# Two mixed layers: attention, feed-forward, memory, state-space and latent-attention branches

A Trainium2 kernel in Tile, and a series of changes to it. Each change is traced through the code, then its result is given.

The kernel walks a static `plan` of matmul groups; it loads each weight piece into `raw` on the sync queue, splits it unit by unit into high and low F32R parts `wh` and `wl` on ScalarE and VectorE, and issues three matmuls per k-tile (for each row half in a `tm` group) into PSUM banks of tag `b`. Splits run `LEAD` units ahead of their matmuls, and a group's `evac` moves its banks into 2 KiB tiles of tag `u`, which also hold the residual stream `X`, the transposed features and the large temporaries. Side work such as heads, norms and the state-space groups is written as generators in a `Lane` or as `later` entries, and is emitted between units by a tick count. A `Feat` lookup calls `pump` until the wanted k-tile exists, so a reader is never emitted ahead of its producer. Each engine takes its work in the emitted order, and slots of a tag are given at first write.

## The inputs

The reference program's inputs, by name, type and shape:

~~~text
x: float32 [1, 256, 2048]
p: float32 [1, 1, 256, 256]
w_in: float32 [1, 2048, 10240]
w_sb_out: float32 [1, 1024, 2048]
w_ca_out: float32 [1, 1024, 2048]
w_mix_out: float32 [1, 2048, 2048]
rel_bias: float32 [1, 8, 192]
g_mix: float32 [1, 2048]
g_ffn: float32 [1, 2048]
g_ple: float32 [1, 2048]
g_final: float32 [2048]
w_ffn_in: float32 [1, 2048, 11264]
w_ffn_out: float32 [1, 5632, 2048]
w_ple_in: float32 [1, 256, 2048]
w_ple_gate: float32 [1, 2048, 2048]
mem_2: float32 [1, 256, 2048]
positions_2: int32 [1, 256]
mem_norm_w_2: float32 [2048]
norm0_w_2: float32 [2048]
w_in0_2: float32 [2048, 10272]
sc_conv_w_2: float32 [3, 1024]
ssd_conv_w_2: float32 [4, 3072]
ssd_conv_b_2: float32 [3072]
ssd_dt_bias_2: float32 [32]
ssd_a_log_2: float32 [32]
ssd_d_2: float32 [32]
ssd_norm_w_2: float32 [2048]
mem_k0_2: float32 [2048, 512]
mem_v0_2: float32 [2048, 512]
w_out0_2: float32 [3584, 2048]
norm1_w_2: float32 [2048]
w_in1_2: float32 [2048, 4416]
mla_q_norm_w_2: float32 [768]
mla_kv_norm_w_2: float32 [512]
mla_w_uq_2: float32 [768, 3072]
mla_w_ukv_2: float32 [512, 4096]
mem_k1_2: float32 [2048, 512]
mem_v1_2: float32 [2048, 512]
w_out1_2: float32 [2560, 2048]
final_norm_w_2: float32 [2048]
~~~

## The kernel

This version passes the check below. Parts that the changes do not touch are left out, as marked.

~~~python
import heapq
from collections import deque
import concourse.bass as bass
import concourse.tile as tile
from concourse import mybir
from concourse.masks import make_identity
F32 = mybir.dt.float32
F32R = mybir.dt.float32r
BF16 = mybir.dt.bfloat16
I32 = mybir.dt.int32
AF = mybir.ActivationFunctionType
ALU = mybir.AluOpType
AX = mybir.AxisListType
P = 128
S = 256
D = 2048
EPS = 1e-6
NEG = -1e30
N_UNITS = 62
LEAD = 4
W_BUFS = 6
DH = 128
TWO_PI = 6.283185307179586
VEC = {}
_off = 0
# ... lines 26 to 32 left out
NV = _off
class Piece:
    def __init__(self, ap, kts, nc, split="k"):
        self.ap, self.kts, self.nk, self.nc, self.split = ap, kts, len(kts), nc, split
        self.raw = None
    def units(self):
        if self.split == "k":
            if self.nk == 1:
# ... lines 41 to 46 left out
    def __init__(self, mode, x, pieces, evac):
        self.mode, self.x, self.pieces, self.evac = mode, x, pieces, evac
class Unit:
    def __init__(self, group, gi, pi, piece, box, first, last):
        self.group, self.gi, self.pi, self.piece, self.box = group, gi, pi, piece, box
        self.first, self.last = first, last
        self.wh = self.wl = None
def tile_model(tc, A):
    nc = tc.nc
    from contextlib import ExitStack
    with ExitStack() as ctx:
        sb = ctx.enter_context(tc.tile_pool(name="sb", bufs=1))
        pp = ctx.enter_context(tc.tile_pool(name="pp", bufs=8, space=bass.MemoryType.PSUM))
        ctx.enter_context(tc.manual_schedule())
        _model(tc, nc, sb, pp, A)
def _model(tc, nc, sb, pp, A):
    counter = [0]
    def nm(p):
        counter[0] += 1
        return f"{p}{counter[0]}"
    def unit(shape=(P, 512), dt=F32):
        return sb.tile(list(shape), dt, name=nm("u"), tag="u", bufs=N_UNITS)
    def small(n=2):
        return sb.tile([P, 32], F32, name=nm("s"), tag="s", bufs=40)[:, :n]
    def keep(shape, dt, name):
        return sb.tile(list(shape), dt, name=name, tag=name, bufs=1)
    def bank():
        return pp.tile([P, 512], F32, name=nm("b"), tag="b")
    table = [None]
    def act(out, in_, func, scale=1.0, bias=0.0, accum=None):
        if func in (AF.Exp, AF.Ln):
            if table[0] != "E":
                nc.scalar.preload_act_table_set("natural_log_exp_and_others")
                table[0] = "E"
        elif func in (AF.Silu, AF.Sigmoid, AF.Sin):
            table[0] = func
        kw = {}
        if accum is not None:
            kw["accum_out"] = accum
        nc.scalar.activation(out=out, in_=in_, func=func, scale=scale, bias=bias, **kw)
    def copy(out, in_, scale=1.0):
        act(out, in_, AF.Copy, scale=scale)
    def tt(out, a, b, op):
        nc.vector.tensor_tensor(out=out, in0=a, in1=b, op=op)
    def stt(out, a, scalar, b, op0, op1):
        nc.vector.scalar_tensor_tensor(out=out, in0=a, scalar=scalar, in1=b, op0=op0, op1=op1)
    def tsc(out, a, s1, s2, op0, op1=None):
        if op1 is None:
            nc.vector.tensor_scalar(out=out, in0=a, scalar1=s1, scalar2=None, op0=op0)
        else:
            nc.vector.tensor_scalar(out=out, in0=a, scalar1=s1, scalar2=s2, op0=op0, op1=op1)
    def mm(out, lhsT, rhs, start=True, stop=True):
        nc.tensor.matmul(out=out, lhsT=lhsT, rhs=rhs, start=start, stop=stop)
    now = [0]
    seq = [0]
    due = []
    def later(d, fn):
        seq[0] += 1
        heapq.heappush(due, (now[0] + d, seq[0], fn))
    class Lane:
        def __init__(self, width):
            self.width, self.active, self.wait = width, 0, deque()
        def add(self, gen):
            self.wait.append(gen)
            self.fill()
        def fill(self):
            while self.active < self.width and self.wait:
                self.active += 1
                g = self.wait.popleft()
                later(1, lambda g=g: self.step(g))
        def step(self, g):
            try:
                d = next(g)
            except StopIteration:
                self.active -= 1
                self.fill()
                return
            later(d, lambda: self.step(g))
    def run_due():
        while due and due[0][0] <= now[0]:
            heapq.heappop(due)[2]()
    def pump():
        assert due, "nothing left to emit"
        heapq.heappop(due)[2]()
    def tick():
        now[0] += 1
        run_due()
    ident = keep([P, P], F32, "ident")
    make_identity(nc, ident)
    triu = keep([P, P], F32, "triu")
    nc.gpsimd.memset(triu, 1.0)
    nc.gpsimd.affine_select(out=triu, in_=triu, compare_op=ALU.is_ge, fill=0.0, base=0, pattern=[[1, P]], channel_multiplier=-1)
    slow = keep([P, P], F32, "slow")
    nc.gpsimd.memset(slow, 1.0)
    nc.gpsimd.affine_select(out=slow, in_=slow, compare_op=ALU.is_gt, fill=0.0, base=0, pattern=[[-1, P]], channel_multiplier=1)
    ones = keep([P, P], F32, "ones")
    nc.gpsimd.memset(ones, 1.0)
    identb = keep([P, P], BF16, "identb")
    nc.vector.tensor_copy(out=identb, in_=ident)
    mneg = keep([P, P], BF16, "mneg")
    nc.gpsimd.memset(mneg, 0.0)
    nc.gpsimd.affine_select(out=mneg, in_=mneg, compare_op=ALU.is_ge, fill=NEG, base=0, pattern=[[-1, P]], channel_multiplier=1)
    perm = keep([P, P], F32, "perm")
    for b in range(4):
        nc.gpsimd.tensor_copy(out=perm[:, 32 * b : 32 * b + 32], in_=ident[:, 32 * (b ^ 1) : 32 * (b ^ 1) + 32])
    vec = keep([P, NV], F32, "vec")
    nc.gpsimd.dma_start(out=vec, in_=A["vecs"])
    def v(name, i=0, n=1):
        return vec[:, VEC[name] + i : VEC[name] + i + n]
    X = [[unit() for _ in range(2)] for _ in range(4)]
    def load_x(c):
        for t in range(2):
            nc.sync.dma_start(out=X[c][t], in_=A["x"][t * P : (t + 1) * P, c * 512 : (c + 1) * 512])
    def rsqrt_small(ms, n, scale):
        vv = small(n)
        tsc(vv, ms, scale, EPS, ALU.mult, ALU.add)
        r0 = small(n)
        act(r0, vv, AF.Ln)
        act(r0, r0, AF.Exp, scale=-0.5)
        q = small(n)
        tt(q, r0, r0, ALU.mult)
        tt(q, q, vv, ALU.mult)
        tsc(q, q, -0.5, 1.5, ALU.mult, ALU.add)
        r = small(n)
        tt(r, r0, q, ALU.mult)
        return r
    def square_sum(src, acc, scale=1.0):
        scr = unit()
        n = src.shape[-1]
        act(scr[:, :n], src, AF.Square, scale=scale, accum=acc)
    def split(dst_h, dst_l, src):
        copy(dst_h, src)
        tt(dst_l, src, dst_h.bitcast(F32), ALU.subtract)
    def split_scaled(dst_h, dst_l, src, sc):
        copy(dst_h, src, scale=sc)
        stt(dst_l, src, sc, dst_h.bitcast(F32), ALU.mult, ALU.subtract)
    class Feat:
        def __init__(self):
            self.t = {}
        def pair(self, j):
            return unit((P, 2, 256), F32R), unit((P, 2, 256), F32R)
        def put(self, kt, h, l):
            self.t[kt] = (h, l)
        def __getitem__(self, kt):
            while kt not in self.t:
                pump()
            return self.t[kt]
    def transpose_tm(dst, kt0, srcs, gname=None, goff=0, npair=2):
        for j in range(npair):
            b = bank()
            for m in range(2):
                for t in range(2):
                    nc.tensor.transpose(
                        out=b[:, m * 256 + t * P : m * 256 + (t + 1) * P],
                        in_=srcs[t][:, (2 * j + m) * P : (2 * j + m + 1) * P],
                        identity=ident,
                    )
            h, l = dst.pair(0)
            if gname is None:
                split(h.rearrange("p a b -> p (a b)"), l.rearrange("p a b -> p (a b)"), b)
            else:
                for m in range(2):
                    split_scaled(h[:, m, :], l[:, m, :], b[:, m * 256 : (m + 1) * 256], v(gname, goff + 2 * j + m))
            for m in range(2):
                dst.put(kt0 + 2 * j + m, h[:, m, :], l[:, m, :])
    class Norm:
        def __init__(self, gname):
            self.gname = gname
            self.h = Feat()
            self.acc = small(8)
            self.r = self.rbc = None
        def column(self, c, delay):
            for t in range(2):
                square_sum(X[c][t], self.acc[:, t * 4 + c : t * 4 + c + 1])
            if self.gname is not None and delay is not None:
                later(delay, lambda: transpose_tm(self.h, 4 * c, X[c], self.gname, 4 * c))
            if c == 3:
                self.finish()
# ... lines 225 to 232 left out
        def spread(self):
            self.rbc = spread_rows(self.r)
        def get_rbc(self):
            while self.rbc is None:
                pump()
            return self.rbc
# ... lines 239 to 246 left out
    def x_add(c, t, src):
        tt(X[c][t], X[c][t], src, ALU.add)
    plan = []
    def tm_group(x, aps, ktl, ncol, evac):
        plan.append(Group("tm", x, [Piece(a, k, ncol) for a, k in zip(aps, ktl)], evac))
    def fm_pair(x, aps, nk, mcol, evac):
        ks = list(range(nk))
        plan.append(Group("fm", x, [Piece(a, ks, mcol, "k" if mcol == P else "c") for a in aps], evac))
    def fours(n):
        return [list(range(i, min(i + 4, n))) for i in range(0, n, 4)]
    n_mix, n_ffn, n_ple = Norm("g_mix"), Norm("g_ffn"), Norm("g_ple")
    n_0, n_1, n_f = Norm("norm0"), Norm("norm1"), Norm(None)
    attn = Lane(2)
    def head_out(dst, j, m, yp, gate=None):
        if m == 0 or (j not in dst.open):
            dst.open[j] = dst.pair(j)
        h, l = dst.open[j]
        if gate is None:
            split(h[:, m, :], l[:, m, :], yp)
        else:
            y = unit()
            tt(y[:, :256], yp, gate, ALU.mult)
            split(h[:, m, :], l[:, m, :], y[:, :256])
        dst.put(2 * j + m, h[:, m, :], l[:, m, :])
    y_sb, y_ca = Feat(), Feat()
    y_sb.open, y_ca.open = {}, {}
    def pv(a, v0, v1):
        yp = bank()
        mm(yp[:, :256], v0, a[:, :256], True, False)
        mm(yp[:, P:256], v1, a[:, 256:384], False, True)
        return yp[:, :256]
    def sb_head(h, q, k, v0, v1):
# ... lines 279 to 293 left out
        def past(t):
            for o in (0, 256):
                nc.gpsimd.affine_select(
                    out=t[:, o : o + P], in_=t[:, o : o + P], compare_op=ALU.is_gt, fill=0.0, base=0,
                    pattern=[[1, P]], channel_multiplier=-1,
                )
# ... lines 300 to 333 left out
    def ca_head(h, q, k, v0, v1):
# ... lines 335 to 349 left out
        head_out(y_ca, h // 2, h % 2, pv(pt, v0, v1))
    def v_evac(store, g, nrm):
        def f(ps):
            for t in range(2):
                o = unit()
                copy(o, ps[t], scale=nrm.r[:, t : t + 1])
                store[g, t] = o
        return f
    def branch(pre, head, scale_q):
# ... lines 359 to 362 left out
        for j in range(4):
            def ev(ps, j=j, what=0):
                o = unit()
                if (what == 0) == scale_q:
                    tt(o, ps, n_mix.get_rbc(), ALU.mult)
                else:
                    copy(o, ps)
                if what == 0:
                    qs[j] = o
                    return
                for m in range(2):
                    h = 2 * j + m
                    sl = slice((h % 4) * P, (h % 4 + 1) * P)
                    attn.add(head(h, qs[j][:, m * 256 : (m + 1) * 256], o[:, m * 256 : (m + 1) * 256],
                                  vs[h // 4, 0][:, sl], vs[h // 4, 1][:, sl]))
            fm_pair(n_mix.h, [A[f"q_{pre}"][2 * j + m] for m in range(2)], 16, P, ev)
            fm_pair(n_mix.h, [A[f"k_{pre}"][2 * j + m] for m in range(2)], 16, P, lambda ps, ev=ev: ev(ps, what=1))
    branch("sb", sb_head, True)
    branch("ca", ca_head, False)
    gates = {}
    for g in range(8):
        def ev(ps, g=g):
            for t in range(2):
                o = unit()
                copy(o, ps[t], scale=n_mix.r[:, t : t + 1])
                gates[g, t] = o
        tm_group(n_mix.h, [A["gate"][g, i] for i in range(4)], fours(16), 512, ev)
    merged = Feat()
    part = {}
    for c in range(4):
        def ev_sb(ps, c=c):
            for t in range(2):
                a = gates[c, t]
                act(a, a, AF.Sigmoid)
                tt(a, a, ps[t], ALU.mult)
                part[c, t] = a
        def ev_ca(ps, c=c):
            for t in range(2):
                b = gates[4 + c, t]
                act(b, b, AF.Sigmoid)
                tt(b, b, ps[t], ALU.mult)
                tt(part[c, t], part[c, t], b, ALU.add)
            later(2, lambda: transpose_tm(merged, 4 * c, [part[c, 0], part[c, 1]]))
        tm_group(y_sb, [A["sb_out"][c, i] for i in range(2)], fours(8), 512, ev_sb)
        tm_group(y_ca, [A["ca_out"][c, i] for i in range(2)], fours(8), 512, ev_ca)
    def resid(nrm, c):
        def f(ps):
            for t in range(2):
                x_add(c, t, ps[t])
            nrm.column(c, 2)
        return f
    for c in range(4):
        tm_group(merged, [A["mix_out"][c, i] for i in range(4)], fours(16), 512, resid(n_ffn, c))
    base = 0
    for part_i, ng in enumerate((6, 5)):
        hid = Feat()
        for g in range(ng):
            gg = base + g
            sg = {}
            def ev_g(ps, sg=sg):
                for t in range(2):
                    o = unit()
                    act(o, ps[t], AF.Silu, scale=n_ffn.r[:, t : t + 1])
                    sg[t] = o
            def ev_u(ps, sg=sg, hid=hid, g=g):
                for t in range(2):
                    stt(sg[t], ps[t], n_ffn.r[:, t : t + 1], sg[t], ALU.mult, ALU.mult)
                later(2, lambda: transpose_tm(hid, 4 * g, [sg[0], sg[1]]))
            tm_group(n_ffn.h, [A["ffn_in"][gg, i] for i in range(4)], fours(16), 512, ev_g)
            tm_group(n_ffn.h, [A["ffn_in"][11 + gg, i] for i in range(4)], fours(16), 512, ev_u)
        for c in range(4):
            if part_i == 0:
                def ev(ps, c=c):
                    for t in range(2):
                        x_add(c, t, ps[t])
            else:
                ev = resid(n_ple, c)
            tm_group(hid, [A["ffn_out"][c, base + i] for i in range(ng)], fours(4 * ng), 512, ev)
        base += ng
    memn = Feat()
    MX = {}
    def mem_gen():
        for c in range(4):
            for t in range(2):
                MX[c, t] = unit()
                nc.gpsimd.dma_start(out=MX[c, t], in_=A["mem"][t * P : (t + 1) * P, c * 512 : (c + 1) * 512])
        yield 4
        acc = small(8)
        for c in range(4):
            for t in range(2):
                square_sum(MX[c, t], acc[:, t * 4 + c : t * 4 + c + 1])
        ms = small(2)
        nc.vector.tensor_reduce(out=ms, in_=acc.rearrange("p (t c) -> p t c", t=2), op=ALU.add, axis=AX.X)
        r = rsqrt_small(ms, 2, 1.0 / D)
        yield 1
        for c in range(4):
            for t in range(2):
                copy(MX[c, t], MX[c, t], scale=r[:, t : t + 1])
            yield 1
            transpose_tm(memn, 4 * c, [MX[c, 0], MX[c, 1]], "memnorm", 4 * c)
            yield 1
        MX.clear()
    pf = Feat()
    def p_load():
        t = unit((P, 2, 256))
        nc.gpsimd.dma_start(out=t, in_=A["p"])
        h, l = pf.pair(0)
        split(h.rearrange("p a b -> p (a b)"), l.rearrange("p a b -> p (a b)"), t.rearrange("p a b -> p (a b)"))
        for m in range(2):
            pf.put(m, h[:, m, :], l[:, m, :])
    n_mid = Norm(None)
    def mid_gen():
        gm = {}
        for c in range(4):
            gm[c] = unit()
            nc.gpsimd.dma_start(out=gm[c], in_=A["g_mid"][c * 512 : (c + 1) * 512].partition_broadcast(P))
        yield 2
        for c in range(4):
            for t in range(2):
                stt(X[c][t], X[c][t], n_mid.r[:, t : t + 1], gm[c], ALU.mult, ALU.mult)
            n_0.column(c, 2)
            yield 1
    side = Lane(1)
    for c in range(4):
        sg = {}
        def ev_g(ps, sg=sg, c=c):
            if c == 0:
                side.add(mem_gen())
            for t in range(2):
                o = unit()
                act(o, ps[t], AF.Sigmoid, scale=n_ple.r[:, t : t + 1])
                sg[t] = o
        def ev_p(ps, sg=sg, c=c):
            for t in range(2):
                tt(sg[t], sg[t], ps[t], ALU.mult)
                x_add(c, t, sg[t])
            n_mid.column(c, 1)
            if c == 3:
                side.add(mid_gen())
        tm_group(n_ple.h, [A["ple_gate"][c, i] for i in range(4)], fours(16), 512, ev_g)
        tm_group(pf, [A["ple_in"][c, 0]], [[0, 1]], 512, ev_p)
    if "x1" in A:
        def dump():
            for c in range(4):
                for t in range(2):
                    nc.gpsimd.dma_start(out=A["x1"][t * P : (t + 1) * P, c * 512 : (c + 1) * 512], in_=X[c][t])
        n_1.dump = dump
    mk, mv = {}, {}
    for l in range(2):
        for j in range(2):
            def ev(ps, l=l, j=j):
                o = unit()
                copy(o, ps)
                for m in range(2):
                    mk[l, 2 * j + m] = o[:, m * 256 : (m + 1) * 256]
            fm_pair(memn, [A[f"mem_k{l}"][2 * j + m] for m in range(2)], 16, P, ev)
        def ev(ps, l=l):
            for t in range(2):
                o = unit()
                copy(o, ps[t])
                mv[l, t] = o
        tm_group(memn, [A[f"mem_v{l}"][0, i] for i in range(4)], fours(16), 512, ev)
    def mem_head(l, h, q, gate, nrm, dst, jt):
        zp = bank()
        for t in range(2):
# ... lines 528 to 537 left out
        copy(pt, tp)
        yield 2
        yp = bank()
        for kt in range(2):
            mm(yp[:, :256], mv[l, kt][:, h * P : (h + 1) * P], pt[:, kt * 256 : (kt + 1) * 256], kt == 0, kt == 1)
        head_out(dst, jt, h % 2, yp[:, :256], gate)
    def mem_branch(l, nrm, qap, zap, dst, kt0):
        qs, zs = {}, {}
        for j in range(2):
            def evq(ps, j=j):
                o = unit()
                copy(o, ps)
                qs[j] = o
            fm_pair(nrm.h, [qap[2 * j + m] for m in range(2)], 16, P, evq)
        for j in range(2):
            def evz(ps, j=j):
                o = unit()
                tt(o, ps, nrm.get_rbc(), ALU.mult)
                act(o, o, AF.Silu)
                zs[j] = o
                for m in range(2):
                    h = 2 * j + m
                    sl = slice(m * 256, (m + 1) * 256)
                    attn.add(mem_head(l, h, qs[j][:, sl], zs[j][:, sl], nrm, dst, kt0 // 2 + j))
            fm_pair(nrm.h, [zap[2 * j + m] for m in range(2)], 16, P, evz)
    ycat = Feat()
    ycat.open = {}
# ... lines 565 to 570 left out
    nc.vector.tensor_copy(out=slowr, in_=slow)
    dte = keep([P, 32], F32, "dte")
    ea = keep([P, 32], F32, "ea")
    def ev_dt(ps):
# ... lines 575 to 601 left out
    def conv_pair(ps, m0):
        u = unit((P, 2, 256))
        tt(u.rearrange("p a b -> p (a b)"), ps, n_0.get_rbc(), ALU.mult)
        o = unit((P, 2, 256))
        for m in range(2):
            w0 = (m0 + m) * 4
            tsc(o[:, m, :], u[:, m, :], v("ssdw", w0 + 3), None, ALU.mult)
            for d in range(1, 4):
                stt(o[:, m, d:], u[:, m, : 256 - d], v("ssdw", w0 + 3 - d), o[:, m, d:], ALU.mult, ALU.add)
        return o
    def conv_act(o, m0):
        for m in range(2):
            act(o[:, m, :], o[:, m, :], AF.Silu, bias=v("convb", m0 + m))
    bcf = {}
    bmt = [None]
    cbm = {}
    def cb_gen():
        tp = bank()
        for g in range(4):
            nc.tensor.transpose(out=tp[:, g * P : (g + 1) * P], in_=bcf[g // 2][:, g % 2, :P], identity=ident)
        bmt[0] = unit()
        copy(bmt[0], tp)
        for j in range(2):
            b = bank()
            for m in range(2):
                for c in range(2):
                    sl = slice(c * P, (c + 1) * P)
                    mm(b[:, (2 * m + c) * P : (2 * m + c + 1) * P], bcf[j][:, m, sl], bcf[2 + j][:, m, sl])
            o = unit((P, 4, P))
            tt(o, b.rearrange("p (a b) -> p a b", a=4), triu.unsqueeze(1).to_broadcast([P, 4, P]), ALU.mult)
            for m in range(2):
                for c in range(2):
                    cbm[2 * j + m, c] = o[:, 2 * m + c, :]
        yield 1
    for j in range(4):
        def ev(ps, j=j):
            o = conv_pair(ps, 16 + 2 * j)
            conv_act(o, 16 + 2 * j)
            bcf[j] = o
            if j == 3:
                ssd.add(cb_gen())
        fm_pair(n_0.h, [A["xbc"][16 + 2 * j + m] for m in range(2)], 16, P, ev)
    ssd = Lane(1)
    mem_branch(0, n_0, A["mq0"], A["mz0"], ycat, 24)
    def ssd_group(g, xs, z):
        hs = slice(8 * g, 8 * g + 8)
        def wide(a):
            return a.rearrange("p (h d) -> p h d", h=8)
        def bc(a):
            return a.unsqueeze(2).to_broadcast([P, 8, 64])
        xdt, y = [], []
        for c in range(2):
            tp = bank()
            for m in range(4):
                nc.tensor.transpose(out=tp[:, m * P : (m + 1) * P], in_=xs[m // 2][:, m % 2, c * P : (c + 1) * P], identity=ident)
            xd, yd = unit(), unit()
            tt(wide(xd), wide(tp), bc(dt[:, c, hs]), ALU.mult)
            tt(wide(yd), wide(tp), bc(v("ssd_d", 8 * g, 8)), ALU.mult)
            xdt.append(xd)
            y.append(yd)
        xe = unit()
        tt(wide(xe), wide(xdt[0]), bc(dte[:, hs]), ALU.mult)
        yield 2
        sp = bank()
        mm(sp, bmt[0][:, g * P : (g + 1) * P], xe)
        st = unit()
        copy(st, sp)
        for c in range(2):
            dec = []
            for hf in range(2):
                hh = slice(8 * g + 4 * hf, 8 * g + 4 * hf + 4)
                ar = bank()
                ws = []
                for q in range(2):
                    w = unit((P, 4, P), F32R)
                    nc.gpsimd.tensor_tensor(
                        out=w, in0=triu.unsqueeze(1).to_broadcast([P, 4, P]),
                        in1=dtas[:, q, c, hh].unsqueeze(2).to_broadcast([P, 4, P]), op=ALU.mult)
                    ws.append(w)
                yield 2
                for q in range(2):
                    mm(ar, slowr, ws[q].rearrange("p a b -> p (a b)"), q == 0, q == 1)
                d = unit((P, 4, P))
                act(d.rearrange("p a b -> p (a b)"), ar, AF.Exp)
                tt(d, d, cbm[g, c].unsqueeze(1).to_broadcast([P, 4, P]), ALU.mult)
                dec.append(d)
                yield 2
            yb = bank()
            for i in range(8):
                mm(yb[:, i * 64 : (i + 1) * 64], dec[i // 4][:, i % 4, :], xdt[c][:, i * 64 : (i + 1) * 64])
            tt(y[c], y[c], yb, ALU.add)
            if c:
                ob = bank()
                mm(ob, bcf[2 + g // 2][:, g % 2, P:], st)
                o = unit()
                tt(wide(o), wide(ob), bc(ea[:, hs]), ALU.mult)
                tt(y[c], y[c], o, ALU.add)
            tt(y[c], y[c], z[c], ALU.mult)
            s = small(1)
            square_sum(y[c], s)
            r = rsqrt_small(s, 1, 1.0 / 512)
            tsc(y[c], y[c], r, None, ALU.mult)
            yield 2
        transpose_tm(ycat, 8 + 4 * g, y, "ssdnorm", 4 * g)
    for g in range(4):
        st = {"z": {}, "x": {}}
        def ev_z(ps, st=st):
            for t in range(2):
                o = unit()
                act(o, ps[t], AF.Silu, scale=n_0.r[:, t : t + 1])
                st["z"][t] = o
        tm_group(n_0.h, [A["ssd_z"][g, i] for i in range(4)], fours(16), 512, ev_z)
        for j in range(2):
            def ev_x(ps, st=st, j=j, g=g):
                st["x"][j] = conv_pair(ps, 4 * g + 2 * j)
                if j == 1:
                    for i in range(2):
                        conv_act(st["x"][i], 4 * g + 2 * i)
                    ssd.add(ssd_group(g, st["x"], st["z"]))
            fm_pair(n_0.h, [A["xbc"][4 * g + 2 * j + m] for m in range(2)], 16, P, ev_x)
    for c in range(2):
        st = {}
        def ev_c(ps, st=st):
            for t in range(2):
                o = unit()
                copy(o, ps[t], scale=n_0.r[:, t : t + 1])
                st["u", t] = o
        def ev_v(ps, st=st, c=c):
            for t in range(2):
                stt(st["u", t], ps[t], n_0.r[:, t : t + 1], st["u", t], ALU.mult, ALU.mult)
            def conv():
                for j in range(2):
                    b = bank()
# ... lines 735 to 739 left out
                    for m in range(2):
                        w0 = (4 * c + 2 * j + m) * 3
                        copy(o[:, m, :], b[:, m * 256 : (m + 1) * 256], scale=v("scw", w0 + 2))
                        for d in range(1, 3):
                            stt(o[:, m, d:], b[:, m * 256 : (m + 1) * 256 - d], v("scw", w0 + 2 - d), o[:, m, d:], ALU.mult, ALU.add)
                    st["o", j] = o
            later(2, conv)
        def ev_z(ps, st=st):
            for t in range(2):
                o = unit()
                act(o, ps[t], AF.Silu, scale=n_0.r[:, t : t + 1])
                st["w", t] = o
        def ev_b(ps, st=st, c=c):
            for t in range(2):
                stt(st["w", t], ps[t], n_0.r[:, t : t + 1], st["w", t], ALU.mult, ALU.mult)
            def fin():
                for j in range(2):
                    b = bank()
# ... lines 758 to 761 left out
                    o = st["o", j].rearrange("p a b -> p (a b)")
                    tt(o, o, b, ALU.mult)
                    h, l = ycat.pair(0)
                    split(h.rearrange("p a b -> p (a b)"), l.rearrange("p a b -> p (a b)"), o)
                    for m in range(2):
                        ycat.put(4 * c + 2 * j + m, h[:, m, :], l[:, m, :])
            later(2, fin)
        for nme, ev in (("c", ev_c), ("v", ev_v), ("z", ev_z), ("b", ev_b)):
            tm_group(n_0.h, [A[f"sc_{nme}"][c, i] for i in range(4)], fours(16), 512, ev)
    def dump_feat(f, n, name):
        for kt in range(n):
            h, l = f[kt]
            o = unit()
            tt(o[:, :256], h.bitcast(F32), l.bitcast(F32), ALU.add)
            nc.gpsimd.dma_start(out=A[name][kt], in_=o[:, :256])
    order = (6, 2, 3, 4, 5, 0, 1)
    for c in range(4):
        ks = fours(28)
        tm_group(ycat, [A["out0"][c, i] for i in order], [ks[i] for i in order], 512, resid(n_1, c))
    if "y0" in A:
        e0 = plan[-4].evac
        def ev(ps):
            e0(ps)
            dump_feat(ycat, 28, "y0")
        plan[-4].evac = ev
    cos2, sin2 = unit(), unit()
    def rope_tables():
        pi = unit((P, 256), I32)
        nc.gpsimd.dma_start(out=pi, in_=A["pos"].partition_broadcast(P))
        yield 4
        i1 = 0.159149169921875
        import numpy as np
        full = 1.0 / TWO_PI
        m = int(round(full * 2.0**14))
        i1 = m / 2.0**14
        m2 = int(round((full - i1) * 2.0**27))
        i2 = m2 / 2.0**27
        i3 = float(np.float32(full - i1 - i2))
        assert abs(m) < 4096 and abs(m2) < 4096
        RM = 12582912.0
        ang = unit((P, 256))
        nc.vector.tensor_copy(out=ang, in_=pi)
        tsc(ang, ang, v("inv"), None, ALU.mult)
        ah = unit((P, 256), F32R)
        nc.vector.tensor_copy(out=ah, in_=ang)
        ah = ah.bitcast(F32)
        al = unit((P, 256))
        tt(al, ang, ah, ALU.subtract)
        yield 1
        acc, p, t = unit((P, 256)), unit((P, 256)), unit((P, 256))
        def minus_frac(out, p):
            tsc(t, p, RM, None, ALU.add)
            stt(out, t, RM, p, ALU.subtract, ALU.subtract)
        tsc(p, ah, i1, None, ALU.mult)
        minus_frac(acc, p)
        for src, k in ((ah, i2), (al, i1)):
            tsc(p, src, k, None, ALU.mult)
            minus_frac(p, p)
            tt(acc, acc, p, ALU.add)
            yield 1
        tsc(p, al, i2, None, ALU.mult)
        tt(acc, acc, p, ALU.subtract)
        tsc(p, ang, i3, None, ALU.mult)
        tt(acc, acc, p, ALU.subtract)
        yield 1
        for shift, dst in ((-0.25, cos2), (0.0, sin2)):
            if shift:
                tsc(p, acc, shift, None, ALU.add)
            else:
                nc.vector.tensor_copy(out=p, in_=acc)
            minus_frac(p, p)
            tsc(p, p, 0.49999997, -0.49999997, ALU.min, ALU.max)
            act(dst[:, :256], p, AF.Sin, scale=TWO_PI)
            yield 1
        tsc(sin2[:, :256], sin2[:, :256], v("sign"), None, ALU.mult)
        for d in (cos2, sin2):
            nc.vector.tensor_copy(out=d[:, 256:], in_=d[:, :256])
        tables[0] = True
# ... lines 840 to 842 left out
    nr = {}
    def lat_evac(which, col, n, last):
        def f(ps):
            if (which, "acc") not in lat:
                lat[which, "acc"] = small(4)
            acc = lat[which, "acc"]
            src = []
            for t in range(2):
                o = unit()
                copy(o[:, :n], ps[t][:, :n], scale=n_1.r[:, t : t + 1])
                k = t * 2 + (1 if col else 0)
                square_sum(o[:, :n], acc[:, k : k + 1])
                src.append(o)
            later(2, lambda: transpose_tm(cqkv[which], col // P, src, which + "norm", col // P, npair=n // 256))
            if last:
                ms = small(2)
                a2 = acc.rearrange("p (t c) -> p t c", t=2)
                if which == "q":
                    nc.vector.tensor_reduce(out=ms, in_=a2, op=ALU.add, axis=AX.X)
                else:
                    nc.vector.tensor_copy(out=ms, in_=a2[:, :, 0])
                nr[which] = rsqrt_small(ms, 2, 1.0 / (768 if which == "q" else 512))
                if which == "q":
                    nr["qs"] = small(2)
                    tsc(nr["qs"], nr["q"], 192.0 ** -0.5, None, ALU.mult)
                else:
                    later(2, lambda: nr.__setitem__("kvbc", spread_rows(nr["kv"])))
# ... lines 870 to 884 left out
    def ev_kr(ps):
        a = unit()
        tt(a[:, :256], ps[:, :256], n_1.get_rbc()[:, :256], ALU.mult)
        def fin():
            o = roped(a, 256)
            k2 = unit((P, 2, 256))
            nc.gpsimd.memset(k2, 0.0)
            nc.vector.tensor_copy(out=k2[0:64, 0, :], in_=o[0:64, :256])
            nc.vector.tensor_copy(out=k2[64:128, 1, :], in_=o[64:128, :256])
            krs[0] = k2
        later(2, fin)
    fm_pair(n_1.h, [A["kr"]], 16, P, ev_kr)
    ycat1 = Feat()
    ycat1.open = {}
    zc = {}
    for j in range(8):
        def ev(ps, j=j):
            o = unit()
            tt(o, ps, n_1.get_rbc(), ALU.mult)
            act(o, o, AF.Silu)
            for m in range(2):
                zc[2 * j + m] = o[:, m * 256 : (m + 1) * 256]
        fm_pair(n_1.h, [A["zc"][2 * j + m] for m in range(2)], 16, P, ev)
    mem_branch(1, n_1, A["mq1"], A["mz1"], ycat1, 16)
    mla = Lane(2)
    def mla_head(h, qn, qr, kn, v0, v1):
        k2 = krs[0][:, h % 2, :]
        zp = bank()
        mm(zp[:, :P], qn[:, :P], kn[:, :P], True, False)
        mm(zp[:, :P], qr[:, :P], k2[:, :P], False, False)
        mm(zp[:, :P], identb, mneg, False, True)
        mm(zp[:, P:384], qn[:, P:], kn, True, False)
        mm(zp[:, P:384], qr[:, P:], k2, False, False)
        mm(zp[:, 256:384], identb, mneg, False, True)
        pr = unit()
        softmax_rows(zp, P, nr["qs"], pr[:, :384])
# ... lines 921 to 924 left out
    for j in range(4):
        st = {}
        def ev_n(ps, st=st, i=0):
            o = unit()
            copy(o, ps)
            st["qn", i] = o
        def ev_r(ps, st=st):
            a = unit()
            copy(a, ps)
            def fin():
                st["qr"] = roped(a, 512)
            later(1, fin)
# ... lines 937 to 961 left out
    def gf_load():
        for c in range(4):
            gfin[c] = unit()
            nc.gpsimd.dma_start(out=gfin[c], in_=A["g_last"][c * 512 : (c + 1) * 512].partition_broadcast(P))
    order1 = (0, 1, 2, 4, 3)
    for c in range(4):
        ks = fours(20)
        def ev(ps, c=c):
            if c == 0:
                gf_load()
            resid(n_f, c)(ps)
            if c < 3:
                def pre():
                    for t in range(2):
                        tt(X[c][t], X[c][t], gfin[c], ALU.mult)
                later(4, pre)
            else:
                for t in range(2):
                    tt(X[3][t], X[3][t], gfin[3], ALU.mult)
        tm_group(ycat1, [A["out1"][c, i] for i in order1], [ks[i] for i in order1], 512, ev)
    if "y1" in A:
        e1 = plan[-4].evac
        def ev(ps):
            e1(ps)
            dump_feat(ycat1, 20, "y1")
        plan[-4].evac = ev
    for c in range(4):
        later(2 * c, lambda c=c: transpose_tm(n_mix.h, 4 * c, X[c], "g_mix", 4 * c))
        later(2 * c + 1, lambda c=c: n_mix.column(c, None))
    starts = {"p": False}
    units = []
    for gi, g in enumerate(plan):
        for pi, pc in enumerate(g.pieces):
            us = pc.units()
            for ui, box in enumerate(us):
                units.append(Unit(g, gi, pi, pc, box, pi == 0 and ui == 0, pi == len(g.pieces) - 1 and ui == len(us) - 1))
    pieces = [pc for g in plan for pc in g.pieces]
    nxt_piece = [0]
    nxt_split = [0]
    def load_piece():
        pc = pieces[nxt_piece[0]]
        nxt_piece[0] += 1
        if nxt_piece[0] <= 4:
            load_x(nxt_piece[0] - 1)
        pc.raw = sb.tile([P, 2048], F32, name=nm("raw"), tag="raw", bufs=3)
        nc.sync.dma_start(out=pc.raw[:, : pc.nk * pc.nc], in_=pc.ap)
    def split_unit():
        u = units[nxt_split[0]]
        nxt_split[0] += 1
        pc = u.piece
        while pc.raw is None:
            load_piece()
        k0, k1, c0, c1 = u.box
        nk, ncol = k1 - k0, c1 - c0
        n = nk * ncol
        wh = sb.tile([P, 1024], F32R, name=nm("wh"), tag="wh", bufs=W_BUFS)
        wl = sb.tile([P, 1024], F32R, name=nm("wl"), tag="wl", bufs=W_BUFS)
        if ncol == pc.nc:
            src, dh, dl = pc.raw[:, k0 * ncol : k1 * ncol], wh[:, :n], wl[:, :n]
        else:
            src = pc.raw[:, : pc.nk * pc.nc].rearrange("p (k c) -> p k c", k=pc.nk)[:, :, c0:c1]
            dh, dl = (w[:, :n].rearrange("p (k c) -> p k c", k=nk) for w in (wh, wl))
        copy(dh, src)
        tt(dl, src, dh.bitcast(F32), ALU.subtract)
        u.wh = wh[:, :n].rearrange("p (k c) -> p k c", k=nk)
        u.wl = wl[:, :n].rearrange("p (k c) -> p k c", k=nk)
    psums = None
    for ui, u in enumerate(units):
        while nxt_split[0] < min(ui + LEAD + 1, len(units)):
            split_unit()
        while nxt_piece[0] < len(pieces) and nxt_piece[0] <= pieces_index(units, nxt_split[0]) + 2:
            load_piece()
        g = u.group
        if u.group.x is pf and not starts["p"]:
            starts["p"] = True
            p_load()
        if g.evac.__name__ == "ev_dt" and u.first:
            side.add(rope_tables())
        k0, k1, c0, c1 = u.box
        if g.mode == "tm":
            if u.first:
                psums = [bank(), bank()]
            xs = [g.x[u.piece.kts[k0 + i]] for i in range(k1 - k0)]
            for t in range(2):
                o = psums[t][:, : u.piece.nc]
                for i, (xh, xl) in enumerate(xs):
                    fst = u.first and i == 0
                    lst = u.last and i == k1 - k0 - 1
                    mm(o, xh[:, t * P : (t + 1) * P], u.wh[:, i, :], fst, False)
                    mm(o, xh[:, t * P : (t + 1) * P], u.wl[:, i, :], False, False)
                    mm(o, xl[:, t * P : (t + 1) * P], u.wh[:, i, :], False, lst)
        else:
            if u.first:
                psums = bank()
            if u.piece.split == "k":
                m = u.pi
                st, en = k0 == 0, k1 == u.piece.nk
            else:
                m = 0 if c0 == 0 else 1
                st = en = True
            o = psums[:, m * 256 : (m + 1) * 256]
            n = k1 - k0
            for i in range(n):
                xh, xl = g.x[u.piece.kts[k0 + i]]
                mm(o, u.wh[:, i, :], xh, st and i == 0, False)
                mm(o, u.wh[:, i, :], xl, False, False)
# ... lines 1068 to 1074 left out
    for c in range(4):
        for t in range(2):
# ... lines 1077 to 1080 left out
            (nc.sync if t == 0 else nc.scalar).dma_start(
                out=A["out"][t * P : (t + 1) * P, c * 512 : (c + 1) * 512], in_=X[c][t])
def pieces_index(units, i):
    cache = pieces_index.__dict__
    if cache.get("of") is not units:
        idx, n, last = [], -1, None
        for u in units:
            if u.piece is not last:
                n += 1
                last = u.piece
            idx.append(n)
        cache["of"], cache["idx"] = units, idx
    idx = cache["idx"]
    return idx[min(i, len(idx) - 1)]
def _layout(inp):
    import numpy as np
    c = np.ascontiguousarray
    def tm(w, kp=4, n=512):
        k, cols = w.shape
        return c(w.reshape(k // (kp * P), kp, P, cols // n, n).transpose(3, 0, 2, 1, 4)).reshape(cols // n, k // (kp * P), P, kp * n)
    def fm(w, m=P):
        k, cols = w.shape
        return c(w.reshape(k // P, P, cols // m, m).transpose(2, 1, 0, 3)).reshape(cols // m, P, (k // P) * m)
    def col(a):
        return np.asarray(a).reshape(-1, P).T
# ... lines 1106 to 1144 left out
    vecs = {
# ... lines 1146 to 1151 left out
        "inv": np.tile(np.power(10000.0, -np.arange(32) / 32.0).astype(np.float32), 4)[:, None],
        "sign": np.tile(np.repeat(np.array([-1.0, 1.0], np.float32), 32), 2)[:, None],
# ... lines 1154 to 1158 left out
def kernel(**inputs):
# ... lines 1160 to 1163 left out
    aps = {
        k: nc.dram_tensor(f"in_{k}", a.shape, mybir.dt.from_np(a.dtype), kind="ExternalInput").ap()
        for k, a in arrays.items()
    }
    aps["out"] = nc.dram_tensor("out", (S, D), F32, kind="ExternalOutput").ap()
# ... lines 1169 to 1173 left out
~~~

## The check

Each version is built for the chip and then run in the instruction-level simulator with its race detector on. The run must end, and the outputs must be finite and agree with the reference within bounds. A version can fail by a data race (a PSUM bank conflict among them), a semaphore race, a deadlock, NaN or inf, wrong values, a read of memory that it has not written, or a refusal by the build. The simulator fills memory that was never written with NaN and refuses most reads of bytes that still belong to an earlier tile. Tile gives a tile its slot at its first write; tiles of one tag take their slots in the order in which the code first writes them, while other ready work may be reordered; a deadlock over slots is found when the kernel is built.

## Change 1, to the kernel above

~~~diff
--- before.py
+++ after.py
@@ -150,7 +150,7 @@
     for b in range(4):
         nc.gpsimd.tensor_copy(out=perm[:, 32 * b : 32 * b + 32], in_=ident[:, 32 * (b ^ 1) : 32 * (b ^ 1) + 32])
     vec = keep([P, NV], F32, "vec")
-    nc.gpsimd.dma_start(out=vec, in_=A["vecs"])
+    nc.sync.dma_start(out=vec, in_=A["vecs"])
     def v(name, i=0, n=1):
         return vec[:, VEC[name] + i : VEC[name] + i + n]
     X = [[unit() for _ in range(2)] for _ in range(4)]
@@ -257,6 +257,8 @@
     n_mix, n_ffn, n_ple = Norm("g_mix"), Norm("g_ffn"), Norm("g_ple")
     n_0, n_1, n_f = Norm("norm0"), Norm("norm1"), Norm(None)
     attn = Lane(2)
+    side = Lane(1)
+    ssd = Lane(1)
     def head_out(dst, j, m, yp, gate=None):
         if m == 0 or (j not in dst.open):
             dst.open[j] = dst.pair(j)
@@ -386,6 +388,9 @@
                 o = unit()
                 copy(o, ps[t], scale=n_mix.r[:, t : t + 1])
                 gates[g, t] = o
+                if g == 7:
+                    for q in range(8):
+                        later(q + 1, lambda q=q, t=t: act(gates[q, t], gates[q, t], AF.Sigmoid))
         tm_group(n_mix.h, [A["gate"][g, i] for i in range(4)], fours(16), 512, ev)
     merged = Feat()
     part = {}
~~~

The change loads `vec` from the sync queue, creates the `side` and `ssd` lanes earlier as well, and schedules deferred Sigmoid calls on all `gates` tiles once the last gate group is evacuated. Two things are to be checked: whether every `gates` tile passes through Sigmoid exactly once before it is multiplied, and whether each deferred Sigmoid is emitted before `ev_sb` or `ev_ca` uses that tile.

For `g == 7`, `ev` queues `act(gates[q, t], gates[q, t], AF.Sigmoid)` for q from 0 to 7 in each of its two passes over `t`: sixteen in-place calls, one per `gates` tile. The diff leaves `act(a, a, AF.Sigmoid)` in `ev_sb`, on `gates[c, t]`, and `act(b, b, AF.Sigmoid)` in `ev_ca`, on `gates[4 + c, t]`. Over c from 0 to 3 those are sixteen more calls on the same tiles. Every tile gets Sigmoid twice.

The deferred calls have delays of 1 to 8 ticks. A `sb_out` or `ca_out` group has two pieces 2048 wide, and `wh` holds 1024 columns, so four units pass before each evacuation. At a tick per unit, q = 0 is emitted at 1 before `ev_sb` at 4, and q = 4 at 5 before `ev_ca` at 8.

The multiplies therefore read sigmoid(sigmoid(x)), which lies between 0.5 and 0.731 where the gate should span 0 to 1. `part`, `merged` and the residual `X` take wrong values from there on.

Verdict: it gives wrong values.

Result: the version gave wrong values.

~~~text
output 0 (1, 256, 2048): relative error 1.130e+00 (under 2e-2 is asked for); farthest at (0, 59, 436): 3.005436658859253 for -2.9727587699890137
~~~

## Change 2, to the kernel above

~~~diff
--- before.py
+++ after.py
@@ -409,7 +409,7 @@
         def f(ps):
             for t in range(2):
                 x_add(c, t, ps[t])
-            nrm.column(c, 2)
+            nrm.column(c, 1)
         return f
     for c in range(4):
         tm_group(merged, [A["mix_out"][c, i] for i in range(4)], fours(16), 512, resid(n_ffn, c))
@@ -427,7 +427,7 @@
             def ev_u(ps, sg=sg, hid=hid, g=g):
                 for t in range(2):
                     stt(sg[t], ps[t], n_ffn.r[:, t : t + 1], sg[t], ALU.mult, ALU.mult)
-                later(2, lambda: transpose_tm(hid, 4 * g, [sg[0], sg[1]]))
+                later(1, lambda: transpose_tm(hid, 4 * g, [sg[0], sg[1]]))
             tm_group(n_ffn.h, [A["ffn_in"][gg, i] for i in range(4)], fours(16), 512, ev_g)
             tm_group(n_ffn.h, [A["ffn_in"][11 + gg, i] for i in range(4)], fours(16), 512, ev_u)
         for c in range(4):
~~~

The change shortens from two ticks to one the delay before `transpose_tm` runs on the columns that `resid` updates and on the `sg` tiles from `ev_u`. Two things are to be checked: whether each earlier transpose is still emitted after the last write of the `X[c]` or `sg` tiles it reads, and whether its `b` banks and `u` slots can be freed by work already emitted.

`resid` emits both `x_add(c, t, ps[t])` calls before `nrm.column(c, 1)`, and `ev_u` emits both `stt` writes of `sg[t]` before its `later(1, ...)`. A queued entry runs only from a subsequent `tick` or `pump`, so the transposes still stand after these writes in the emitted order, and the tracked dependency makes TensorE wait for them. The next writer of `X[c]` is a later group's evacuation, and `sg` has no further writer.

`transpose_tm` takes two banks per call, and the `split` or `split_scaled` that reads each is emitted right behind it. With two `psums` just evacuated and two for the next group, six of eight are in use.

For slots, the feed-forward groups need 8 `X`, 16 of `n_ffn.h`, 24 of `hid` and 2 `sg`: 50. Under `out0` there are 8 `X`, `cos2`, `sin2`, 4 `mk` and `mv`, 28 of `ycat` and 12 of `n_1.h`: 54, plus two `scr`. The transposes of c = 3 follow the last read of `ycat`. The delay enters neither count, and 62 slots cover both.

Verdict: it passes the check.

Result: the version passed the check.

## Change 3, to the kernel above

~~~diff
--- before.py
+++ after.py
@@ -743,7 +743,7 @@
                         for d in range(1, 3):
                             stt(o[:, m, d:], b[:, m * 256 : (m + 1) * 256 - d], v("scw", w0 + 2 - d), o[:, m, d:], ALU.mult, ALU.add)
                     st["o", j] = o
-            later(2, conv)
+            later(1, conv)
         def ev_z(ps, st=st):
             for t in range(2):
                 o = unit()
@@ -765,7 +765,7 @@
                     split(h.rearrange("p a b -> p (a b)"), l.rearrange("p a b -> p (a b)"), o)
                     for m in range(2):
                         ycat.put(4 * c + 2 * j + m, h[:, m, :], l[:, m, :])
-            later(2, fin)
+            later(1, fin)
         for nme, ev in (("c", ev_c), ("v", ev_v), ("z", ev_z), ("b", ev_b)):
             tm_group(n_0.h, [A[f"sc_{nme}"][c, i] for i in range(4)], fours(16), 512, ev)
     def dump_feat(f, n, name):
~~~

The change shortens from two ticks to one the delay before `conv` runs after `ev_v` and before `fin` runs after `ev_b`. Two things are to be checked: whether `conv` has filled `st["o", j]` for both values of `j` before `fin` reads it, and whether the `b` banks and `u` slots both take at the earlier tick can be freed by work already emitted.

`ev_v` queues `conv`, and `ev_b` queues `fin` after the whole "z" and "b" groups. `due` is a heap on due time and then sequence number, so `conv` is popped first even under `pump`. Its loop over `range(2)` ends each pass with `st["o", j] = o`, so both entries exist when `fin` reads them; `st` is fresh for each c.

Both functions take one `b` bank per pass, and the copies, `stt` or `tt` that read it are emitted in the same call. For slots, count a tick per unit. The first `conv` meets `ssd_group` 2 after its last `d`: 30 for `X`, `cos2`, `sin2`, `n_0.h`, layer-1 `mk` and `mv`, 12 of `ycat`, 3 for `bcf[3]`, `cbm` and `bmt`, 4 for group 3's `z` and `x`, 7 for group 2, 2 `st["u", t]`. Two `o` make 60.

The first `fin` meets group 3 after its first `yb`: 30, 16 of `ycat`, 4 for `o` and `w`, 2, and 5 for the group, 57; its four h and l tiles make 61. The second `conv` reaches 58, and the second `fin` follows the last read of `n_0.h`. All fit in 62.

Verdict: it passes the check.

Result: the version passed the check.

## Change 4, to the kernel above

~~~diff
--- before.py
+++ after.py
@@ -446,7 +446,7 @@
             for t in range(2):
                 MX[c, t] = unit()
                 nc.gpsimd.dma_start(out=MX[c, t], in_=A["mem"][t * P : (t + 1) * P, c * 512 : (c + 1) * 512])
-        yield 4
+        yield 6
         acc = small(8)
         for c in range(4):
             for t in range(2):
@@ -454,7 +454,7 @@
         ms = small(2)
         nc.vector.tensor_reduce(out=ms, in_=acc.rearrange("p (t c) -> p t c", t=2), op=ALU.add, axis=AX.X)
         r = rsqrt_small(ms, 2, 1.0 / D)
-        yield 1
+        yield 2
         for c in range(4):
             for t in range(2):
                 copy(MX[c, t], MX[c, t], scale=r[:, t : t + 1])
~~~

The change lengthens two waits in `mem_gen`, from four ticks to six after the `MX` loads and from one to two after `rsqrt_small`. Two things are to be checked: whether the `u` slots cover the `MX` tiles over their longer life beside the other live tiles, and whether `memn` and the `mid_gen` queued behind in `side` are still emitted before their readers.

`mem_gen` writes 8 `MX` tiles, then for each c turns two of them into four `memn` tiles, so the two together never exceed 2 + 16 = 18. Beside them the `ple_gate` groups keep 8 `X`, 16 of `n_ple.h`, 2 of `pf` and 2 `sg`: 46, plus a few scratch tiles. The length of a wait does not enter this sum. `mid_gen` cannot start until `mem_gen` has ended, since `side = Lane(1)`, and it is added by `ev_p` at `c == 3`, after `n_ple.h` is last read. Its phase holds 8 `X`, 16 of `memn`, 16 of `n_0.h`, 4 `gm` and 8 `mk` and `mv`: 52. Both phases fit in 62 slots.

The generator now takes 1 + 6 + 2 + 8 = 17 ticks. It is added at the first `ev_g`, and two `ple_in` units and three rounds of ten, 32 units, come before the first `mem_k` group, so `memn` is complete and the lane free for `mid_gen`. Besides, `Feat.__getitem__` calls `pump()` until the k-tile is present, so no matmul on `memn` or `n_0.h` is emitted ahead of its producer.

Verdict: it passes the check.

Result: the version passed the check.

## Change 5, to the kernel above

~~~diff
--- before.py
+++ after.py
@@ -1001,8 +1001,6 @@
     def load_piece():
         pc = pieces[nxt_piece[0]]
         nxt_piece[0] += 1
-        if nxt_piece[0] <= 4:
-            load_x(nxt_piece[0] - 1)
         pc.raw = sb.tile([P, 2048], F32, name=nm("raw"), tag="raw", bufs=3)
         nc.sync.dma_start(out=pc.raw[:, : pc.nk * pc.nc], in_=pc.ap)
     def split_unit():
@@ -1014,8 +1012,8 @@
         k0, k1, c0, c1 = u.box
         nk, ncol = k1 - k0, c1 - c0
         n = nk * ncol
-        wh = sb.tile([P, 1024], F32R, name=nm("wh"), tag="wh", bufs=W_BUFS)
-        wl = sb.tile([P, 1024], F32R, name=nm("wl"), tag="wl", bufs=W_BUFS)
+        wh = sb.tile([P, 1024], F32R, name=nm("wh"), tag="wh", bufs=4)
+        wl = sb.tile([P, 1024], F32R, name=nm("wl"), tag="wl", bufs=4)
         if ncol == pc.nc:
             src, dh, dl = pc.raw[:, k0 * ncol : k1 * ncol], wh[:, :n], wl[:, :n]
         else:
@@ -1041,12 +1039,12 @@
         if g.mode == "tm":
             if u.first:
                 psums = [bank(), bank()]
-            xs = [g.x[u.piece.kts[k0 + i]] for i in range(k1 - k0)]
-            for t in range(2):
-                o = psums[t][:, : u.piece.nc]
-                for i, (xh, xl) in enumerate(xs):
-                    fst = u.first and i == 0
-                    lst = u.last and i == k1 - k0 - 1
+            for i in range(k1 - k0):
+                xh, xl = g.x[u.piece.kts[k0 + i]]
+                fst = u.first and i == 0
+                lst = u.last and i == k1 - k0 - 1
+                for t in range(2):
+                    o = psums[t][:, : u.piece.nc]
                     mm(o, xh[:, t * P : (t + 1) * P], u.wh[:, i, :], fst, False)
                     mm(o, xh[:, t * P : (t + 1) * P], u.wl[:, i, :], False, False)
                     mm(o, xl[:, t * P : (t + 1) * P], u.wh[:, i, :], False, lst)
~~~

The change removes the `load_x` call from `load_piece`, gives `wh` and `wl` four buffers each instead of six, and interleaves the two row halves inside the token-major matmul loop. Two things are to be checked: whether every `X` tile is written from `A["x"]` before it is read, and whether four `wh` and `wl` slots hold all units that `LEAD` splits ahead of their matmuls.

In the printed lines `load_x` was called only from `load_piece`, with `nxt_piece[0] - 1` for the first four pieces. With the call gone, no printed line copies `A["x"]` into `X`, while `square_sum(X[c][t], ...)` and `transpose_tm(n_mix.h, 4 * c, X[c], ...)` read it. That is a read of unwritten memory, which the simulator would meet when it runs; a slot deadlock is found earlier, at build.

At `ui` = 0 the loop `while nxt_split[0] < min(ui + LEAD + 1, len(units))` splits five units before any matmul. Four `copy(dh, src)` calls take the four `wh` slots; the fifth waits in ScalarE's FIFO. The first slot is freed by unit 0's matmuls, which read `n_mix.h`. Those k-tiles come from `transpose_tm`, emitted only when `g.x[...]` calls `pump()`, after the five splits. Their high part is written by `copy(dst_h, src, scale=sc)`, also on ScalarE, behind the fifth split.

So the fifth copy waits for unit 0, and unit 0 for a copy behind the fifth. The third piece's `raw` stays held by the waiting split, so later pieces stop as well.

Verdict: it deadlocks.

Result: the version deadlocked.

~~~text
DeadlockException: Deadlock detected!
Tile wh29_138 (needed by I-140, InstActivation from kernel.py::86) is waiting for a slot of tag 'wh' of pool 'sb' (bufs=4); all of that tag's slots are held by wh19_118, wh21_122, wh24_128, wh26_132.
Tile raw45_190 (needed by I-191, InstDMACopy from kernel.py::1005) is waiting for a slot of tag 'raw' of pool 'sb' (bufs=3); all of that tag's slots are held by raw28_136, raw31_142, raw32_144.
If the tiles on a line above must be live at the same time, raise bufs= for their tag or give some of them another tag.
  line 1167, in kernel: with tile.TileContext(nc) as tc:
~~~

## Change 6, on top of change 4

~~~diff
--- before.py
+++ after.py
@@ -95,6 +95,8 @@
             nc.vector.tensor_scalar(out=out, in0=a, scalar1=s1, scalar2=None, op0=op0)
         else:
             nc.vector.tensor_scalar(out=out, in0=a, scalar1=s1, scalar2=s2, op0=op0, op1=op1)
+    def ptt(out, a, b, op):
+        nc.gpsimd.tensor_tensor(out=out, in0=a, in1=b, op=op)
     def mm(out, lhsT, rhs, start=True, stop=True):
         nc.tensor.matmul(out=out, lhsT=lhsT, rhs=rhs, start=start, stop=stop)
     now = [0]
@@ -113,7 +115,7 @@
             while self.active < self.width and self.wait:
                 self.active += 1
                 g = self.wait.popleft()
-                later(1, lambda g=g: self.step(g))
+                later(2, lambda g=g: self.step(g))
         def step(self, g):
             try:
                 d = next(g)
@@ -150,7 +152,7 @@
     for b in range(4):
         nc.gpsimd.tensor_copy(out=perm[:, 32 * b : 32 * b + 32], in_=ident[:, 32 * (b ^ 1) : 32 * (b ^ 1) + 32])
     vec = keep([P, NV], F32, "vec")
-    nc.gpsimd.dma_start(out=vec, in_=A["vecs"])
+    nc.sync.dma_start(out=vec, in_=A["vecs"])
     def v(name, i=0, n=1):
         return vec[:, VEC[name] + i : VEC[name] + i + n]
     X = [[unit() for _ in range(2)] for _ in range(4)]
@@ -257,6 +259,8 @@
     n_mix, n_ffn, n_ple = Norm("g_mix"), Norm("g_ffn"), Norm("g_ple")
     n_0, n_1, n_f = Norm("norm0"), Norm("norm1"), Norm(None)
     attn = Lane(2)
+    side = Lane(1)
+    ssd = Lane(1)
     def head_out(dst, j, m, yp, gate=None):
         if m == 0 or (j not in dst.open):
             dst.open[j] = dst.pair(j)
@@ -386,6 +390,9 @@
                 o = unit()
                 copy(o, ps[t], scale=n_mix.r[:, t : t + 1])
                 gates[g, t] = o
+                if g == 7:
+                    for q in range(8):
+                        later(q + 1, lambda q=q, t=t: act(gates[q, t], gates[q, t], AF.Sigmoid))
         tm_group(n_mix.h, [A["gate"][g, i] for i in range(4)], fours(16), 512, ev)
     merged = Feat()
     part = {}
@@ -393,13 +400,11 @@
         def ev_sb(ps, c=c):
             for t in range(2):
                 a = gates[c, t]
-                act(a, a, AF.Sigmoid)
                 tt(a, a, ps[t], ALU.mult)
                 part[c, t] = a
         def ev_ca(ps, c=c):
             for t in range(2):
                 b = gates[4 + c, t]
-                act(b, b, AF.Sigmoid)
                 tt(b, b, ps[t], ALU.mult)
                 tt(part[c, t], part[c, t], b, ALU.add)
             later(2, lambda: transpose_tm(merged, 4 * c, [part[c, 0], part[c, 1]]))
@@ -436,7 +441,12 @@
                     for t in range(2):
                         x_add(c, t, ps[t])
             else:
-                ev = resid(n_ple, c)
+                def ev(ps, c=c):
+                    resid(n_ple, c)(ps)
+                    if c == 0:
+                        later(1, p_load)
+                    if c == 1:
+                        side.add(mem_gen())
             tm_group(hid, [A["ffn_out"][c, base + i] for i in range(ng)], fours(4 * ng), 512, ev)
         base += ng
     memn = Feat()
@@ -458,9 +468,9 @@
         for c in range(4):
             for t in range(2):
                 copy(MX[c, t], MX[c, t], scale=r[:, t : t + 1])
-            yield 1
+            yield 3
             transpose_tm(memn, 4 * c, [MX[c, 0], MX[c, 1]], "memnorm", 4 * c)
-            yield 1
+            yield 3
         MX.clear()
     pf = Feat()
     def p_load():
@@ -476,18 +486,16 @@
         for c in range(4):
             gm[c] = unit()
             nc.gpsimd.dma_start(out=gm[c], in_=A["g_mid"][c * 512 : (c + 1) * 512].partition_broadcast(P))
-        yield 2
+        yield 3
         for c in range(4):
             for t in range(2):
                 stt(X[c][t], X[c][t], n_mid.r[:, t : t + 1], gm[c], ALU.mult, ALU.mult)
-            n_0.column(c, 2)
             yield 1
-    side = Lane(1)
+            n_0.column(c, 3)
+            yield 2
     for c in range(4):
         sg = {}
         def ev_g(ps, sg=sg, c=c):
-            if c == 0:
-                side.add(mem_gen())
             for t in range(2):
                 o = unit()
                 act(o, ps[t], AF.Sigmoid, scale=n_ple.r[:, t : t + 1])
@@ -553,7 +561,7 @@
             def evz(ps, j=j):
                 o = unit()
                 tt(o, ps, nrm.get_rbc(), ALU.mult)
-                act(o, o, AF.Silu)
+                later(2, lambda: act(o, o, AF.Silu))
                 zs[j] = o
                 for m in range(2):
                     h = 2 * j + m
@@ -636,12 +644,11 @@
     for j in range(4):
         def ev(ps, j=j):
             o = conv_pair(ps, 16 + 2 * j)
-            conv_act(o, 16 + 2 * j)
             bcf[j] = o
+            later(3, lambda: conv_act(o, 16 + 2 * j))
             if j == 3:
-                ssd.add(cb_gen())
+                later(4, lambda: ssd.add(cb_gen()))
         fm_pair(n_0.h, [A["xbc"][16 + 2 * j + m] for m in range(2)], 16, P, ev)
-    ssd = Lane(1)
     mem_branch(0, n_0, A["mq0"], A["mz0"], ycat, 24)
     def ssd_group(g, xs, z):
         hs = slice(8 * g, 8 * g + 8)
@@ -659,9 +666,10 @@
             tt(wide(yd), wide(tp), bc(v("ssd_d", 8 * g, 8)), ALU.mult)
             xdt.append(xd)
             y.append(yd)
+            yield 1
         xe = unit()
-        tt(wide(xe), wide(xdt[0]), bc(dte[:, hs]), ALU.mult)
-        yield 2
+        ptt(wide(xe), wide(xdt[0]), bc(dte[:, hs]), ALU.mult)
+        yield 3
         sp = bank()
         mm(sp, bmt[0][:, g * P : (g + 1) * P], xe)
         st = unit()
@@ -683,7 +691,7 @@
                     mm(ar, slowr, ws[q].rearrange("p a b -> p (a b)"), q == 0, q == 1)
                 d = unit((P, 4, P))
                 act(d.rearrange("p a b -> p (a b)"), ar, AF.Exp)
-                tt(d, d, cbm[g, c].unsqueeze(1).to_broadcast([P, 4, P]), ALU.mult)
+                ptt(d, d, cbm[g, c].unsqueeze(1).to_broadcast([P, 4, P]), ALU.mult)
                 dec.append(d)
                 yield 2
             yb = bank()
@@ -988,7 +996,6 @@
     for c in range(4):
         later(2 * c, lambda c=c: transpose_tm(n_mix.h, 4 * c, X[c], "g_mix", 4 * c))
         later(2 * c + 1, lambda c=c: n_mix.column(c, None))
-    starts = {"p": False}
     units = []
     for gi, g in enumerate(plan):
         for pi, pc in enumerate(g.pieces):
@@ -1027,14 +1034,11 @@
         u.wl = wl[:, :n].rearrange("p (k c) -> p k c", k=nk)
     psums = None
     for ui, u in enumerate(units):
-        while nxt_split[0] < min(ui + LEAD + 1, len(units)):
+        while nxt_split[0] < min(ui + min(LEAD, ui) + 1, len(units)):
             split_unit()
         while nxt_piece[0] < len(pieces) and nxt_piece[0] <= pieces_index(units, nxt_split[0]) + 2:
             load_piece()
         g = u.group
-        if u.group.x is pf and not starts["p"]:
-            starts["p"] = True
-            p_load()
         if g.evac.__name__ == "ev_dt" and u.first:
             side.add(rope_tables())
         k0, k1, c0, c1 = u.box
~~~

The change defers several activations, starts `p_load` and `mem_gen` earlier, retimes lanes and generators, moves two multiplies to GpSimd and ramps up the split lead. Two things are to be checked: whether the `u` slots cover the `pf`, `MX` and `memn` tiles alive beside `hid` and `n_ple.h`, and whether each deferred Sigmoid, Silu and `conv_act` is emitted once, before any reader of its result.

`p_load` and `mem_gen` now start under the last `ffn_out` groups: 8 `X`, 20 of `hid`, 12 of `n_ple.h`, 2 of `pf` and at most 18 of `MX` and `memn` make 60, inside 62. The gate Sigmoids lost their calls in `ev_sb` and `ev_ca`, so each runs once; the `evz` Silu is queued ahead of its `mem_head`, and `conv_act` at 3 precedes `cb_gen` at 4.

`ssd_group` decides. Its yields now sum to 25 and a lane start costs 2, so from the adding of group 0, group 3 starts at 83 and reaches its second `w` pair at 92. At a tick per unit, `ev_c` for c = 1 comes at 48 + 32 + 8 = 88. Live: 30 for `X`, `cos2`, `sin2`, `n_0.h`, layer-1 `mk` and `mv`, 20 of `ycat`, 2 `st["u", t]`, `bcf[3]`, one `cbm` tile, `xdt` 2, `y` 2, `z` 2, `st` 1, `dec` 1: 62.

That `w` waits. `mm(ar, ...)` waits on it, `dec[1]` on `ar`, and `yb`, which releases `dec` and `xdt[0]`, on `dec[1]`. Matmuls go in order, so the remaining reads of `n_0.h` queue behind.

Verdict: it deadlocks.

Result: the version deadlocked.

~~~text
DeadlockException: Deadlock detected!
Tile u2771_16654 (needed by I-16655, InstTensorTensor from kernel.py::685) is waiting for a slot of tag 'u' of pool 'sb' (bufs=62); all of that tag's slots are held by u16_114, u17_115, u1_90, u2001_11803, u2002_11804, u2004_11814, u2005_11815, u2018_11883, u2019_11884, u2021_11894, u2022_11895, u2034_11963, u2035_11964, u2037_11974, u2038_11975, u2060_12077, u2061_12078, u2063_12088, u2064_12089, u2073_12182, u2085_12301, u2108_12441, u2109_12443, u2186_13141, u2207_13319, u2263_13735, u2264_13736, u2303_13931, u2304_13932, u2453_14907, u2454_14908, u2456_14918, u2457_14919, u2517_15308, u251 [cut]
[cut]
~~~
